# A change to a kernel

A Trainium2 kernel in raw Bass. Each change is traced through the code before it is run; then its result is given, and at the end why.

## The inputs

From the reference program:

~~~python
D_MODEL = 2048
BATCH = 1
SEQ = 256
DEPTH = 1
CHUNK = 64
EPS = 1e-6
GMLP_BLOCK = 128
GMLP_WIDTH = D_MODEL // 2
GMLP_GROUPS = 8
GMLP_GROUP_DIM = GMLP_WIDTH // GMLP_GROUPS
HEAD_DIM = 64
N_Q_HEADS = 16
N_KV_HEADS = 4
GQA_GROUP = N_Q_HEADS // N_KV_HEADS
WINDOW = 128
WINDOW_CHUNKS = WINDOW // CHUNK
Q_WIDTH = N_Q_HEADS * HEAD_DIM
KV_WIDTH = N_KV_HEADS * HEAD_DIM
N_BUCKETS = 32
MAX_DISTANCE = 128
D_FF = 4 * D_MODEL
CONV_WIDTH = 3
OFF_U = 0
OFF_V = OFF_U + GMLP_WIDTH
OFF_Q = OFF_V + GMLP_WIDTH
OFF_K = OFF_Q + Q_WIDTH
OFF_KV = OFF_K + KV_WIDTH
OFF_GA = OFF_KV + KV_WIDTH
OFF_GB = OFF_GA + D_MODEL
IN_COLS = OFF_GB + D_MODEL
kernel_name = "hybrid_gmlp_swa_sink_block"
_drawn_inputs = setup_inputs
def setup_inputs(seed: int = 0) -> dict:
    key = jax.random.key(seed)
    ks = jax.random.split(key, 20)
    f32 = jnp.float32
    nrm = lambda k, shp, sc: jax.random.normal(k, shp, f32) * sc
    return {
        "x": nrm(ks[0], (BATCH, SEQ, D_MODEL), 1.0),
        "ln_pre_mix": 1.0 + nrm(ks[1], (D_MODEL,), 0.05),
        "w_in": nrm(ks[2], (D_MODEL, IN_COLS), D_MODEL ** -0.5),
        "ln_v_g": 1.0 + nrm(ks[3], (GMLP_WIDTH,), 0.05),
        "ln_v_b": nrm(ks[4], (GMLP_WIDTH,), 0.02),
        "w_spatial": nrm(ks[5], (GMLP_GROUPS, GMLP_BLOCK, GMLP_BLOCK), GMLP_BLOCK ** -0.5),
        "b_spatial": 1.0 + nrm(ks[6], (GMLP_GROUPS, GMLP_BLOCK), 0.1),
        "rel_bias": nrm(ks[7], (N_BUCKETS, N_Q_HEADS), 0.2),
        "sinks": nrm(ks[8], (N_Q_HEADS,), 0.5),
        "w_a_out": nrm(ks[9], (GMLP_WIDTH, D_MODEL), GMLP_WIDTH ** -0.5),
        "w_b_out": nrm(ks[10], (Q_WIDTH, D_MODEL), Q_WIDTH ** -0.5),
        "w_o": nrm(ks[11], (D_MODEL, D_MODEL), D_MODEL ** -0.5),
        "ln_post_mix": 1.0 + nrm(ks[12], (D_MODEL,), 0.05),
        "ln_pre_ffn": 1.0 + nrm(ks[13], (D_MODEL,), 0.05),
        "w_up": nrm(ks[14], (D_MODEL, 2 * D_FF), D_MODEL ** -0.5),
        "conv_w": nrm(ks[15], (CONV_WIDTH, 2 * D_FF), CONV_WIDTH ** -0.5),
        "w_down": nrm(ks[16], (D_FF, D_MODEL), D_FF ** -0.5),
        "ln_post_ffn": 1.0 + nrm(ks[17], (D_MODEL,), 0.05),
    }
def setup_inputs(seed=0):
    import zlib
    import numpy as np
    out = dict(_drawn_inputs(seed))
    spreads = {}
    factors = {'ln_v_b': 5.617, 'sinks': 8.0}
    for name, (base, spread) in spreads.items():
        noise = np.random.default_rng([zlib.crc32(name.encode()), seed]).standard_normal(out[name].shape)
        drawn = base * np.exp(spread * noise) if base else spread * noise
        out[name] = __import__('jax').numpy.asarray(drawn.astype(out[name].dtype))
    for name, factor in factors.items():
        out[name] = (out[name] * factor).astype(out[name].dtype)
    return out
~~~

## The kernel

This version passes the check below. Parts that the changes do not touch are left out, as marked.

~~~python
import math
from contextlib import ExitStack
import concourse.bass as bass
from concourse import mybir
ALU = mybir.AluOpType
ACT = mybir.ActivationFunctionType
AX = mybir.AxisListType
F32 = mybir.dt.float32
F32R = mybir.dt.float32r
P = 128
S = 256
T = S // P
D = 2048
# ... lines 14 to 24 left out
FF = 4 * D
# ... lines 26 to 30 left out
UNIT = 2048
HALF = UNIT // 2
RAW = 4
RING = 4
GC = 256
# ... lines 36 to 42 left out
N_UP = N_WO + 2 * KD
N_DOWN = N_UP + 2 * 2 * 2 * FF // GC
# ... lines 45 to 52 left out
def block_program(nc, x, x_t, pre_gains, w_in, ln_v_g, ln_v_b, w_spatial, b_spatial, rel_bias, sinks, w_a_out, w_b_out,
# ... lines 54 to 60 left out
    with ExitStack() as ctx:
# ... lines 62 to 65 left out
        raw = sb("raw", [P, RAW, UNIT])
        w_hi = sb("w_hi", [P, RING, HALF], F32R)
        w_lo = sb("w_lo", [P, RING, HALF], F32R)
        actT = sb("actT", [P, KD, 2, S], F32R)
        xs = sb("xs", [P, RING, 2, S], F32R)
# ... lines 71 to 80 left out
        arena = sb("arena", [P, 24640])
# ... lines 82 to 123 left out
        ffT = region(4096, FF // P, S)
# ... lines 125 to 130 left out
        forms = actT[:].rearrange("p k a s -> p (k a s)")
        B1, B2, BT, BLK = 0, 512, 1536, 512
        b_hi, b_lo = forms[:, 0:7 * BLK], forms[:, 7 * BLK:14 * BLK]
        s_hi, s_lo = forms[:, 7168:7680], forms[:, 7680:8192]
# ... lines 135 to 138 left out
        u_hi, u_lo, ident_r = forms[:, 0:2048], forms[:, 2048:4096], forms[:, 4096:4096 + P]
        gain2 = region(22528, D)
        def given(unit):
            return ffT[:, unit.k:unit.k + 2, :].rearrange("p k s -> p (k s)")[:, P:4 * P]
# ... lines 143 to 148 left out
        raw_landed = [sem(f"raw_landed{i}") for i in range(RAW)]
# ... lines 150 to 162 left out
        hi_ready = sem("hi_ready")
        lo_ready = sem("lo_ready")
        half_used = sem("half_used")
# ... lines 166 to 175 left out
        sq_done = sem("sq_done")
# ... lines 177 to 215 left out
        ff_done = sem("ff_done")
        form_summed = sem("form_summed")
# ... lines 218 to 231 left out
        ROOT, RECIP = 32, 64
        MAX, TOP, SHIFT, SINKEXP, SUM, DEN, RDEN = range(7)
        ATT = (10, 9)
        SHIFTED = (6, 5)
# ... lines 236 to 259 stand in the diff
        CONV = 6
        YS = 3
        def head_at(i):
            return i // REP * REP + i % 2 * 2 + i % REP // 2
# ... lines 264 to 267 left out
        def _(sp):
            def load(m, slot, src):
                if not (isinstance(m, int) and m == 0):
                    sp.wait_ge(lo_ready, 8 * m + (2 * slot - 6))
                dst = raw[:, slot, :].rearrange("p (k c) -> p k c", k=src.shape[1])
                sp.dma_start(dst, src).then_inc(raw_landed[slot], 16)
# ... lines 274 to 276 left out
            def units_a(m, w, c0, c1):
                for s in range(RAW):
                    load(m, s, w[:, s % 2 * 8:s % 2 * 8 + 8, bass.ds((c0, c1)[s // 2], GC)])
            def units_b(m, w, i, c0):
                for s in range(RAW):
                    load(m, s, w[:, bass.ds(8 * i + 2 * s, 2), c0:c0 + SW])
            load_x(0)
            for c in range(2):
                sp.dma_start(raw[:, 0, c * 512:(c + 1) * 512], w_in[:, 0, OFF_V + c * 512:OFF_V + (c + 1) * 512])\
                  .then_inc(first_half_landed[c], 16)
            load_x(1)
            for c, landed in enumerate((second_half_landed, raw_landed[0])):
                sp.dma_start(raw[:, 0, HALF + c * 512:HALF + (c + 1) * 512],
                             w_in[:, 1, OFF_V + c * 512:OFF_V + (c + 1) * 512]).then_inc(landed, 16)
            for k, landed in ((2, third_half_landed), (3, raw_landed[1])):
                load_x(k)
                sp.dma_start(raw[:, 1, k % 2 * HALF:(k % 2 + 1) * HALF], w_in[:, k, OFF_V:OFF_V + SW]).then_inc(landed, 16)
# ... lines 294 to 297 left out
            for s in range(RAW):
# ... lines 299 to 309 left out
            for base, turns, off in ((N_QKV // 8, (QW + 2 * KVW) // (2 * GC), OFF_Q),
                                     (N_U // 8, GW // (2 * GC), 0), (N_GATE // 8, 2 * D // (2 * GC), OFF_GA)):
                with sp.Fori(0, turns) as i:
                    units_a(i + base, w_in, i * (2 * GC) + off, i * (2 * GC) + (off + GC))
            with sp.Fori(0, D // (2 * GC)) as i:
                for s in range(RAW):
# ... lines 316 to 319 left out
            for s in range(RAW):
                sp.wait_ge(lo_ready, N_UP + 2 * s - 6)
                both = w_up[:, 4 * s:4 * s + 4, :].rearrange("p k (g c) -> p g k c", g=2)[:, :, :, 0:GC]
                sp.dma_start(raw[:, s, :].rearrange("p (g k c) -> p g k c", g=2, k=4), both).then_inc(raw_landed[s], 16)
            with sp.Fori(1, FF // GC) as i:
                units_a(i + N_UP // 8, w_up, i * GC, i * GC + FF)
            for sweep in range(2):
                with sp.Fori(0, FF // P // 8) as i:
                    units_b(i + (N_DOWN // 8 + sweep * (FF // P // 8)), w_down, i, sweep * SW)
# ... lines 329 to 348 left out
        def _(act):
            def split(m, h, fresh=False, free=None):
                if fresh and h == 2:
                    act.wait_ge(third_half_landed, 16)
                else:
                    act.wait_ge(raw_landed[h // 2], 16 * m + 16)
                if not fresh:
                    act.wait_ge(half_used, 8 * m + (h - RING + 1 if free is None else free))
                act.activation(w_hi[:, h % RING, :], raw[:, h // 2, h % 2 * HALF:(h % 2 + 1) * HALF], ACT.Copy)\
                   .then_inc(hi_ready, 1)
            def split_xs(m, h, src, free=None):
                act.wait_ge(half_used, 8 * m + (h - RING + 1 if free is None else free))
                act.activation(xs[:, h % RING, 0, :], src, ACT.Copy)
                split(m, h, free=free)
            def copy_out(g, bank, used):
                act.wait_ge(half_used, used)
                if not (isinstance(g, int) and g == 0):
                    act.wait_ge(summed, g)
                act.activation(lo_part, ps[:, bank:bank + 2, S:2 * S], ACT.Copy).then_inc(copied, 1)
            def split_x(k):
# ... lines 369 to 371 left out
                act.activation(actT[:, k, 0, :], xT[:, k, :], ACT.Copy, scale=gvec[:, 0, k:k + 1]).then_inc(hi_split, 1)
            def split_rows(which, before, quarter):
                for k in range(4 * quarter, 4 * quarter + 4):
                    act.wait_ge(tr_done, before + k + 1)
                    act.activation(actT[:, k, 0, :], ps[:, 4 + k % 4, 0:S], ACT.Copy, scale=gvec[:, which, k:k + 1])\
                       .then_inc(hi_split, 1)
            def split_early(m, h):
                act.wait_ge(raw_landed[h // 2], 16 * m + 16)
                act.activation(early_hi[h], raw[:, h // 2, h % 2 * HALF:(h % 2 + 1) * HALF], ACT.Copy).then_inc(hi_ready, 1)
            def split_first_rows(which, before, t):
                tokens = slice(t * P, (t + 1) * P)
                for k in range(4):
                    act.wait_ge(tr_done, before + 4 * t + k + 1)
                    act.activation(actT[:, k, 0, tokens], ps[:, 4 + k, tokens], ACT.Copy, scale=gvec[:, which, k:k + 1])\
                       .then_inc(hi_split, 1)
            def square(src, junk, col, done_sem=None):
                act.activation(junk, src, ACT.Square, accum_out=stat[:, col:col + 1]).then_inc(sq_done, 1)
            def root(col, t, before):
                act.wait_ge(ms_done, before + t + 1)
# ... lines 391 to 397 left out
            for c, ready in enumerate((first_columns_ready, hi_ready)):
                act.wait_ge(first_half_landed[c], 16)
                act.activation(w_hi[:, 0, c * 512:(c + 1) * 512], raw[:, 0, c * 512:(c + 1) * 512], ACT.Copy).then_inc(ready, 1)
            for c, (landed, ready) in enumerate(((second_half_landed, first_columns_ready), (raw_landed[0], hi_ready))):
                act.wait_ge(landed, 16)
# ... lines 403 to 413 left out
            for h, k in ((0, 8), (1, 10), (2, 12), (3, 14), (4, None), (5, None), (6, None), (7, None)):
# ... lines 415 to 418 left out
                if h in (3, 4):
                    act.wait_ge(x_rows_landed, 16)
                    if h == 4:
                        act.wait_ge(sq_done, 1)
# ... lines 423 to 426 left out
            for i in range((N_U - N_QKV) // 8):
                m = i + N_QKV // 8
                for h in range(8):
                    split(m, h)
                    if i == 0 and h == 3:
                        for t in range(T):
                            act.wait_ge(rs_done, t + 1)
                            act.wait_ge(half_used, N_QKV)
# ... lines 435 to 441 left out
                    if i == 1 and h in (0, 1):
                        t = h
                        act.wait_ge(z_step, t + 1)
                        act.activation(xs[:, 2 * t:2 * t + 2, :, :], zv[:, t, :], ACT.Square,
                                       bias=stat[:, ZNEG + t:ZNEG + t + 1],
                                       accum_out=stat[:, LNV + t:LNV + t + 1]).then_inc(sq_done, 1)
# ... lines 448 to 475 left out
            act.activation(sink[:].rearrange("p (k a b) -> p k a b", a=2, b=2),
                           sink_nat[:].rearrange("p (k b a) -> p k a b", a=2, b=2), ACT.Copy).then_inc(sink_ready, 1)
# ... lines 478 to 483 left out
            def gate_turn(kv, n, first=False):
# ... lines 485 to 497 left out
                act.activation(w_st, wsT[:, j, :], ACT.Copy).then_inc(staged, 1)
# ... lines 499 to 510 left out
                act.activation(v_st, vband[:, 2 * n:2 * n + 2, bass.ds(kv * HD, HD)], ACT.Copy).then_inc(v_staged, 1)
# ... lines 512 to 515 left out
                act.activation(pT, ps[:, 5, :].rearrange("p (g q) -> p g q", g=REP), ACT.Copy).then_inc(p_cp, 1)
# ... lines 517 to 521 left out
            def y_turn(i, first=False):
                m = i + N_Y // 8
                g = 4 * i + G_Y
                for h in range(8):
                    if first and h in (1, 3):
# ... lines 527 to 531 left out
                        for q in range(2):
                            quarter = h // 2 * 2 + q
                            act.wait_ge(half_used, N_Y - 3 + quarter)
                            act.activation(actT[:, 4 * quarter:4 * quarter + 4, 0, :], branch_out[:, 4 * q:4 * q + 4, :],
                                           ACT.Copy).then_inc(br_hi, 1)
# ... lines 537 to 560 left out
            for sweep in range(2):
                for i in range(2):
                    m = N_WO // 8 + 2 * sweep + i
                    for h in range(8):
                        if sweep == 0 and i == 1 and h == 0:
                            act.wait_ge(y_step, YS * D // GC)
                        split_xs(m, h, gates[:, 8 * i + h, :])
# ... lines 568 to 571 left out
                        if sweep == 1 and i == 0 and h == 3:
                            act.wait_ge(half_used, 8 * m)
# ... lines 574 to 586 left out
            act.wait_ge(half_used, N_UP)
# ... lines 588 to 606 left out
            def gelu_of(it):
                act.wait_ge(conv_step, 2 * CONV * it + CONV)
                if not (isinstance(it, int) and it == 0):
                    act.wait_ge(ff_done, it)
# ... lines 611 to 621 left out
            with act.Fori(2, FF // GC) as it:
                up_turn(it)
            def round_given(unit):
                block = raw[:, unit.slot, :]
                act.wait_ge(raw_landed[unit.slot], unit.landed)
                act.wait_ge(half_used, unit.freed)
                act.activation(b_hi[:, B2:BT], block[:, 2 * BLK:4 * BLK], ACT.Copy).then_inc(form_hi, 1)
                act.activation(b_hi[:, B1:B2], block[:, 0:BLK], ACT.Copy).then_inc(form_hi, 1)
                act.activation(a_hi, given(unit), ACT.Copy).then_inc(form_hi, 1)
            def round_sums(sweep, unit):
                n = SUMS * unit.forms
                act.wait_ge(form_summed, n + 2)
                act.activation(b_hi[:, BT:BT + 2 * BLK], yn[sweep][:, 0, :], ACT.Copy).then_inc(form_hi, 1)
                act.wait_ge(form_summed, n + 6)
                act.activation(s_hi[:, 0:3 * P], s123, ACT.Copy)
# ... lines 637 to 662 stand in the diff
            def round_u():
                act.activation(ident_r, ident[:], ACT.Copy)
# ... lines 665 to 698 stand in the diff
            act.wait_ge(column0_done, 2)
            square(ps[:, 2, :], actT[:, 6, :, :].rearrange("p a s -> p (a s)"), SWEEP_FFN + T + 1)
            act.wait_ge(half_used, N_END)
            square(ps[:, 3, :], actT[:, 7, :, :].rearrange("p a s -> p (a s)"), LAST_SQ[1])
            root(FFN_OUT, 1, 4 * T)
        @block.vector
        def _(dve):
            def split(m, h):
                dve.wait_ge(hi_ready, 8 * m + (h + 1))
                dve.tensor_tensor(w_lo[:, h % RING, :], raw[:, h // 2, h % 2 * HALF:(h % 2 + 1) * HALF],
                                  w_hi[:, h % RING, :].bitcast(F32), ALU.subtract).then_inc(lo_ready, 1)
            def split_xs(m, h, src):
                dve.wait_ge(hi_ready, 8 * m + (h + 1))
                dve.tensor_tensor(xs[:, h % RING, 1, :], src, xs[:, h % RING, 0, :].bitcast(F32), ALU.subtract)
                split(m, h)
# ... lines 714 to 724 left out
            def recip(col, t, before):
                dve.wait_ge(rt_done, before + t + 1)
                dve.reciprocal(stat[:, RECIP + col + t:RECIP + col + t + 1], stat[:, ROOT + col + t:ROOT + col + t + 1])\
                   .then_inc(rs_done, 1)
                dve.wait_ge(rs_done, before + t + 1)
# ... lines 730 to 737 left out
            def split_rows(which, before, quarter):
                for k in range(4 * quarter, 4 * quarter + 4):
                    dve.wait_ge(hi_split, before + k + 1)
# ... lines 741 to 743 left out
            def split_early(m, h):
                dve.wait_ge(hi_ready, 8 * m + (h + 1))
                dve.tensor_tensor(early_lo[h], raw[:, h // 2, h % 2 * HALF:(h % 2 + 1) * HALF],
                                  early_hi[h].bitcast(F32), ALU.subtract).then_inc(lo_ready, 1)
            def split_first_rows(which, before, t):
                tokens = slice(t * P, (t + 1) * P)
                for k in range(4):
                    dve.wait_ge(hi_split, before + 4 * t + k + 1)
# ... lines 752 to 754 left out
            def total(col, sweep_col, t, sq_before):
                dve.wait_ge(sq_done, sq_before + T + t + 1)
# ... lines 757 to 776 left out
            for h, k in ((0, 8), (1, 10), (2, 12), (3, 14), (4, None), (5, None), (6, None), (7, None)):
# ... lines 778 to 781 left out
                if h == 4:
                    for t in range(T):
                        mean_square(MIX_IN, D, t, sq_done, t + 1)
# ... lines 785 to 795 left out
            for i in range((N_U - N_QKV) // 8):
                m = i + N_QKV // 8
                for h in range(8):
# ... lines 799 to 808 left out
                    if i == 1 and h == 4:
                        for t in range(T):
                            mean_square(LNV, GW, t, sq_done, T + t + 1)
# ... lines 812 to 918 left out
            def branch(g, bank, c, which, is_out=False):
                done = YS * c
# ... lines 921 to 925 left out
                else:
                    dve.wait_ge(y_step, done + 1)
# ... lines 928 to 930 left out
                    dve.wait_ge(y_step, done + 2)
# ... lines 932 to 970 left out
            for sweep in range(2):
                for i in range(2):
                    m = N_WO // 8 + 2 * sweep + i
                    for h in range(8):
# ... lines 975 to 980 left out
                        if sweep == 1 and i == 0 and h == 3:
                            dve.wait_ge(small["gain"], 16)
                            for t in range(T):
                                sweep_out(4, t, x1[:, t, 0:SW], gain[:, 0:SW], sq_done, 2 * T + t + 1)
# ... lines 985 to 1001 left out
            def first_columns_mean(sweep_col, i, sq_count, tot_count):
                dve.wait_ge(sq_done, sq_count)
# ... lines 1004 to 1008 left out
            def last_mean(col, i, sq_count, tot_count):
                dve.wait_ge(sq_done, sq_count)
# ... lines 1011 to 1018 left out
            sweep_out(0, 0, x1[:, 0, SW:D], gain[:, SW:D], sq_done, 3 * T + 1)
            residual(0, 0)
            first_columns_mean(SWEEP_MIX, 0, 4 * T, 2)
            last_out(0, x1[:, 1, SW:D], gain[:, SW:D], sq_done, 4 * T)
# ... lines 1023 to 1028 left out
            last_out(1, x1[:, 1, SW:D], gain[:, SW:D], sq_done, 4 * T + 1)
# ... lines 1030 to 1042 left out
            for t in range(T):
                mean_square(FFN_IN, D, t, sq_done, 4 * T + t + 2)
# ... lines 1045 to 1052 left out
            def conv(g, local, it, src, dst, tile0):
                done = CONV * local
# ... lines 1055 to 1062 left out
                for i in (1, 0):
                    for a in range(2):
                        dve.wait_ge(conv_step, done + (2 * (1 - i) + a + 1))
# ... lines 1066 to 1081 left out
            def value_half(it, first=False):
# ... lines 1083 to 1085 left out
                if not first:
                    dve.wait_ge(ff_done, it)
                conv(g, 2 * it + 1, it, vsum, cval, FF // P)
            def product(it):
                dve.wait_ge(gelu_done, it + 1)
                dve.wait_ge(conv_step, 2 * CONV * it + 2 * CONV)
                dve.tensor_tensor(ffT[:, bass.ds(2 * it, 2), :], gelu, cval, ALU.mult).then_inc(ff_done, 1)
# ... lines 1093 to 1099 left out
                        value_half(it - 1, first=second)
                    if h == 7:
                        gate_half(it)
                        product(it - 1)
            gate_half(0, first=True)
# ... lines 1105 to 1111 stand in the diff
                t13, t2, t4 = two(yn[sweep][:, 0, :]), yn[sweep][:, 1, 0:BLK], yn[sweep][:, 1, BLK:2 * BLK]
                b21, b22 = block[:, 2 * BLK:3 * BLK], block[:, 3 * BLK:4 * BLK]
# ... lines 1114 to 1120 stand in the diff
                dve.wait_ge(form_summed, n + 1)
                dve.tensor_tensor(s2, s1, a11, ALU.subtract).then_inc(form_summed, 1)
                dve.tensor_tensor(s3, a11, a21, ALU.subtract).then_inc(form_summed, 1)
                dve.wait_ge(form_summed, n + 2)
                dve.tensor_tensor(t2, b22, yn[sweep][:, 0, 0:BLK], ALU.subtract).then_inc(form_summed, 1)
                dve.wait_ge(form_summed, n + 3)
                dve.tensor_tensor(s4, a12, s2, ALU.subtract).then_inc(form_summed, 1)
                dve.wait_ge(form_summed, n + 5)
                dve.tensor_tensor(t4, b21, t2, ALU.subtract).then_inc(form_summed, 1)
            def rest(lo, full, hi):
                return dve.tensor_tensor(lo, full, hi.bitcast(F32), ALU.subtract)
            def rest_of_given(unit):
                n = HALVES_HI * unit.forms
                dve.wait_ge(form_hi, n + 1)
                rest(b_lo[:, B2:BT], raw[:, unit.slot, 2 * BLK:4 * BLK], b_hi[:, B2:BT]).then_inc(form_lo, 1)
                dve.wait_ge(form_hi, n + 2)
                rest(b_lo[:, B1:B2], raw[:, unit.slot, 0:BLK], b_hi[:, B1:B2]).then_inc(form_lo, 1)
                dve.wait_ge(form_hi, n + 3)
                rest(a_lo, given(unit), a_hi).then_inc(form_lo, 1)
            def rest_of_sums(sweep, unit):
                n = HALVES_HI * unit.forms
                dve.wait_ge(form_hi, n + 4)
                rest(b_lo[:, BT:BT + 2 * BLK], yn[sweep][:, 0, :], b_hi[:, BT:BT + 2 * BLK]).then_inc(form_lo, 1)
                dve.wait_ge(form_hi, n + 5)
                rest(s_lo[:, 0:3 * P], s123, s_hi[:, 0:3 * P])
                rest(s_lo[:, 3 * P:4 * P], s4, s_hi[:, 3 * P:4 * P]).then_inc(form_lo, 1)
# ... lines 1147 to 1173 stand in the diff
                dve.wait_ge(u_copied, sweep + 1)
                dve.tensor_tensor(u[:, 1, BLK:SW], p6, u[:, 1, 0:BLK], ALU.add).then_inc(u_summed, 1)
                dve.wait_ge(u_summed, 4 * sweep + 1)
                dve.tensor_tensor(u[:, 0, 0:BLK], p7, u[:, 1, BLK:SW], ALU.add).then_inc(u_summed, 1)
                dve.tensor_tensor(u[:, 1, BLK:SW], p5, u[:, 1, BLK:SW], ALU.add).then_inc(u_summed, 1)
                dve.wait_ge(u_summed, 4 * sweep + 2)
                dve.tensor_tensor(u[:, 0, BLK:SW], p5, u[:, 0, 0:BLK], ALU.add).then_inc(u_summed, 1)
            def rest_of_u():
                for t in range(T):
# ... lines 1183 to 1219 stand in the diff
                dve.scalar_tensor_tensor(out=part, in0=yn[sweep][:, t, c0:c1],
                                         scalar=stat[:, RECIP + FFN_OUT + t:RECIP + FFN_OUT + t + 1], in1=part,
                                         op0=ALU.mult, op1=ALU.add).then_inc(fin, 1)
            total(FFN_OUT, SWEEP_FFN, 0, 5 * T + 1)
            mean_square(FFN_OUT, D, 0, tot_done, 4)
            sweep_out(0, 0, yn[1][:, 0, :], gain2[:, SW:D], sq_done, 6 * T + 2)
# ... lines 1226 to 1229 left out
            last_out(0, yn[1][:, 1, :], gain2[:, SW:D], sq_done, 7 * T + 1)
            last_mean(FFN_OUT, 1, 7 * T + 2, 6)
            last_out(1, yn[1][:, 1, :], gain2[:, SW:D], sq_done, 7 * T + 2)
# ... lines 1233 to 1238 left out
        def _(pe):
            def by_hi(h, at, k, c, bank, start, stop):
                return pe.matmul(ps[:, bank + c, :], w_hi[:, h % RING, at:at + P],
                                 actT[:, k, :, :].rearrange("p a s -> p (a s)"), start=start, stop=stop)
            def by_lo(h, at, k, c, bank, start, stop):
                return pe.matmul(ps[:, bank + c, 0:S], w_lo[:, h % RING, at:at + P], actT[:, k, 0, :],
                                 start=start, stop=stop)
            def half_a(m, h, k0, bank, rows_before):
                early = h < EARLY
                hi, lo = (early_hi[h], early_lo[h]) if early else (w_hi[:, h % RING, :], w_lo[:, h % RING, :])
                pe.wait_ge(hi_ready, 8 * m + (h + 1))
# ... lines 1250 to 1254 left out
                pe.wait_ge(lo_ready, 8 * m + (h + 1))
# ... lines 1256 to 1259 left out
                ins.then_inc(half_used, 1)
            def wide_of_tile(m, h, t, columns, bank, rows_before):
                tokens = slice(t * P, (t + 1) * P)
                pe.wait_ge(hi_ready, 8 * m + (h + 1))
# ... lines 1264 to 1273 left out
            def narrow_early(m, h, columns, bank):
                pe.wait_ge(lo_ready, 8 * m + (h + 1))
# ... lines 1276 to 1280 left out
            def pair_a(m, h0, k0, k_first, k_last, bank, lo_first=False, branch_lo=False):
                def run_hi(signal):
                    for h in (h0, h0 + 1):
                        pe.wait_ge(hi_ready, 8 * m + (h + 1))
# ... lines 1285 to 1291 left out
                        if signal:
                            ins.then_inc(half_used, 1)
                def run_lo(signal):
                    for h in (h0, h0 + 1):
                        pe.wait_ge(lo_ready, 8 * m + (h + 1))
# ... lines 1297 to 1303 left out
                        if signal:
                            ins.then_inc(half_used, 1)
# ... lines 1306 to 1311 left out
            def half_b(ready, slot, bank, first, last):
                x_hi, x_lo = xs[:, slot, 0, :], xs[:, slot, 1, :]
                pe.wait_ge(lo_ready, ready)
                for t in range(T):
                    tokens = slice(t * P, (t + 1) * P)
                    for xpart, wpart in ((x_hi, w_hi), (x_hi, w_lo), (x_lo, w_hi)):
                        for c in range(2):
                            ins = pe.matmul(ps[:, bank + 2 * t + c, :], xpart[:, tokens],
                                            wpart[:, slot, c * 512:(c + 1) * 512],
                                            start=(first and xpart is x_hi and wpart is w_hi),
                                            stop=(last and xpart is x_lo))
                ins.then_inc(half_used, 1)
            def last_halves(m, between=None, products=None):
                def tile(t, h, columns):
                    tokens = slice(t * P, (t + 1) * P)
                    slot = h % RING
                    for a, wpart in ((0, w_hi), (0, w_lo), (1, w_hi)):
                        for c in columns:
                            ins = pe.matmul(ps[:, 2 * t + c, :], xs[:, slot, a, tokens],
                                            wpart[:, slot, c * 512:(c + 1) * 512], start=False, stop=(h == 7 and a == 1))
                    return ins
                for h in range(4, 8):
                    if products and h == 7:
                        products()
                    pe.wait_ge(lo_ready, 8 * m + (h + 1))
# ... lines 1337 to 1341 left out
                for h in range(4, 8):
                    tile(1, h, (1,)).then_inc(half_used, 1)
                    if between and h == 5:
                        between()
            def half_v(k):
                slot = k % RING
# ... lines 1348 to 1351 left out
                else:
                    pe.wait_ge(lo_split, k + 1)
                    pe.wait_ge(hi_ready, k + 1)
                for xpart, wpart in ((x_hi, w_hi), (x_lo, w_hi), (x_hi, w_lo)):
                    if wpart is w_lo:
                        pe.wait_ge(lo_ready, k + 1)
                    elif k < 2 and xpart is x_lo:
                        pe.wait_ge(lo_split, k + 1)
                    for c in range(2):
                        if k < 2 and c == 1 and xpart is x_hi and wpart is w_hi:
                            pe.wait_ge(hi_ready, k + 1)
# ... lines 1363 to 1367 left out
                ins.then_inc(half_used, 1)
# ... lines 1369 to 1420 left out
            def gate_turn(kv, n, first=False, last=False):
# ... lines 1422 to 1445 left out
                group_turn(j + N_GATE // 8, 2 * j + G_GATE, {1: scores, 5: turn_probs, 7: lambda: values(j)} if last else {1: scores, 5: turn_probs})
# ... lines 1447 to 1452 left out
            gate_turn(HKV - 1, 1, last=True)
# ... lines 1454 to 1461 left out
            def b_turn(m, bank, halves, first=False, last=False):
                for h in halves:
                    half_b(8 * m + (h + 1), h % RING, bank, first and h == 0, last and h == 7)
            for sweep in range(2):
# ... lines 1466 to 1469 left out
                b_turn(m, bank, range(8), first=True)
                b_turn(m + 1, bank, range(8) if sweep == 0 else range(4), last=True)
# ... lines 1472 to 1492 left out
            narrow_early(m, 0, (0, 1), 0).then_inc(half_used, 1)
# ... lines 1494 to 1496 left out
            narrow_early(m, 1, (1,), 2).then_inc(half_used, 1)
            for place in range(2, 8):
                half_a(m, place, place // 2 * 4, place % 2 * 2, KD + 4)
                if place in (2, 4):
                    turn_rows(place // 2 + 1)
            spread_rrow(4, 2)
            with pe.Fori(1, FF // GC) as it:
                group_turn(it + N_UP // 8, 2 * it + G_UP)
            turns = FF // P // 8
            def seven_products(unit, c_bank, p_bank):
# ... lines 1507 to 1512 left out
                def together(products):
                    for x_part, y_part in ((0, 0), (0, 1), (1, 0)):
                        for x, y, bank, alone in products:
                            ins = pe.matmul(ps[:, bank, :], x[x_part], y[y_part],
                                            start=(unit.first and alone and x_part + y_part == 0),
                                            stop=(unit.last and alone and x_part == 1))
# ... lines 1519 to 1526 left out
                pe.wait_ge(form_lo, HALVES_HI * unit.forms + 3)
                together((p1, p2))
                pe.wait_ge(form_lo, HALVES_HI * unit.forms + 5)
                together((p3, p5, p7))
                pe.wait_ge(lo_ready, unit.before + 2)
                together((p4, p6)).then_inc(half_used, 2)
            def add_products():
                pe.wait_ge(u_rest, T)
                for part in (u_hi, u_lo):
                    for bank in range(4):
# ... lines 1537 to 1558 stand in the diff
_OUTS = [((1, S, D), "float32")]
def bucket_onehot():
    import numpy as np
    rel = np.arange(REL) - (2 * CHUNK - 1)
    exact = BUCKETS // 4
# ... lines 1564 to 1568 left out
def kernel(**inputs):
# ... lines 1570 to 1577 left out
    laid["conv_w"] = inputs["conv_w"].reshape(3, 2 * FF // P, P).transpose(2, 0, 1)
# ... lines 1579 to 1591 left out
~~~

## The check

Each version is built for the chip and then run in the instruction-level simulator with its race detector on. The run must end, and the outputs must be finite and agree with the reference within bounds. A version can fail by a data race, a semaphore race, a deadlock, NaN or inf, wrong values, a read of memory that it has not written, or a refusal by the build. The simulator fills memory that was never written with NaN and refuses most reads of bytes that still belong to an earlier tile.

## Change 1, to the kernel above

~~~diff
--- before.py
+++ after.py
@@ -236,24 +236,27 @@
         XC = 512
         WARM_PASSES = 9
         SUMS, HALVES_HI = 7, 5
-        GROUPS = 5
-        SEVENS = [RAW + 5 * g + x for g in range(GROUPS) for x in (2, 4)]
-        LEFT = 2 * (RAW + 5 * GROUPS) - (FF // P - 8)
+        SEVENS = [(4, 6, 9, 11, 14, 16, 19, 21, 24, 26, 29), (4, 6, 8, 11, 13, 16, 18, 21, 23, 26, 28)]
+        COUNT = len(SEVENS[0])
+        MIDDLE = [range(RAW, SEVENS[sweep][-1] + 1) for sweep in range(2)]
+        LEFT = [range(SEVENS[sweep][-1] + 1, FF // P // 2) for sweep in range(2)]
         DONE = [N_DOWN + FF // P * sweep + 2 * u + j + 1
-                for sweep in range(2) for u in range(FF // P // 2) if u not in SEVENS for j in range(2)]
+                for sweep in range(2) for u in range(FF // P // 2) if u not in SEVENS[sweep] for j in range(2)]
         class Unit:
             def __init__(self, sweep, u):
                 self.k = 2 * u
                 self.before = N_DOWN + FF // P * sweep + 2 * u
                 self.slot = u % RAW
                 self.landed = 16 * (self.before // 2 // RAW + 1)
-                sevens = [x for x in SEVENS if x < u]
-                self.forms = len(SEVENS) * sweep + len(sevens)
-                self.place = (FF // P - 2 * len(SEVENS)) * sweep + 2 * (u - len(sevens))
-                self.freed = N_DOWN + FF // P * sweep + 2 * (sevens[-1] + 1 if sevens else SEVENS[0] - 2)
-                self.first = u == SEVENS[0]
-                self.last = u == SEVENS[-1]
-        SEVENS_DONE = [Unit(sweep, SEVENS[-1]).before + 2 for sweep in range(2)]
+                sevens = [x for x in SEVENS[sweep] if x < u]
+                self.forms = COUNT * sweep + len(sevens)
+                self.place = (FF // P - 2 * COUNT) * sweep + 2 * (u - len(sevens))
+                self.freed = N_DOWN + FF // P * sweep + 2 * (sevens[-1] + 1 if sevens else 0)
+                self.seven = u in SEVENS[sweep]
+                self.first = u == SEVENS[sweep][0]
+                self.last = u == SEVENS[sweep][-1]
+                self.early_sums = u == SEVENS[sweep][0] or self.seven and u - 2 not in SEVENS[sweep]
+        SEVENS_DONE = [Unit(sweep, SEVENS[sweep][-1]).before + 2 for sweep in range(2)]
         def free_at(sweep, h):
             place = Unit(sweep, h // 2).place + h % 2
             return DONE[place - RING] if place >= RING else N_DOWN + place - RING + 1
@@ -637,26 +640,23 @@
                 act.activation(s_hi[:, 3 * P:4 * P], s4, ACT.Copy).then_inc(form_hi, 1)
                 act.wait_ge(form_summed, n + 7)
                 act.activation(b_hi[:, BT + 2 * BLK:BT + 4 * BLK], yn[sweep][:, 1, :], ACT.Copy).then_inc(hi_ready, 2)
-            def down_unit(sweep, unit):
-                for j in range(2):
-                    slot = (unit.place + j) % RING
-                    act.wait_ge(half_used, free_at(sweep, unit.k + j))
-                    act.activation(xs[:, slot, 0, :], ffT[:, unit.k + j, :], ACT.Copy)
-                    act.wait_ge(raw_landed[unit.slot], unit.landed)
-                    act.activation(w_hi[:, slot, :], raw[:, unit.slot, j * HALF:(j + 1) * HALF], ACT.Copy).then_inc(hi_ready, 1)
-            def down_group(sweep, g):
-                o1, o2, s1, o3, s2 = (Unit(sweep, RAW + 5 * g + x) for x in range(5))
-                down_unit(sweep, o1)
-                if s1.first:
-                    round_given(s1)
-                    down_unit(sweep, o2)
-                else:
-                    down_unit(sweep, o2)
-                    round_given(s1)
-                round_sums(sweep, s1)
-                down_unit(sweep, o3)
-                round_given(s2)
-                round_sums(sweep, s2)
+            def down_half(sweep, unit, j):
+                slot = (unit.place + j) % RING
+                act.wait_ge(half_used, free_at(sweep, unit.k + j))
+                act.activation(xs[:, slot, 0, :], ffT[:, unit.k + j, :], ACT.Copy)
+                act.wait_ge(raw_landed[unit.slot], unit.landed)
+                act.activation(w_hi[:, slot, :], raw[:, unit.slot, j * HALF:(j + 1) * HALF], ACT.Copy).then_inc(hi_ready, 1)
+            def down_middle(sweep):
+                if sweep == 1:
+                    act.wait_ge(sq_done, 6 * T + 1)
+                for u in MIDDLE[sweep]:
+                    unit = Unit(sweep, u)
+                    if unit.seven:
+                        round_given(unit)
+                        round_sums(sweep, unit)
+                    else:
+                        down_half(sweep, unit, 0)
+                        down_half(sweep, unit, 1)
             def copy_p1(sweep, used):
                 act.wait_ge(half_used, used)
                 act.activation(yn[sweep][:, 1, 0:BLK], ps[:, 4 * sweep, :], ACT.Copy).then_inc(u_copied, 1)
@@ -665,34 +665,38 @@
                 act.wait_ge(u_summed, 8)
                 for t in range(T):
                     act.activation(u_hi[:, t * SW:(t + 1) * SW], yn[1][:, t, :], ACT.Copy).then_inc(u_rounded, 1)
-            def down_turn(sweep, i, first=False, last=False):
-                m = i + (N_DOWN // 8 + sweep * (FF // P // 8))
+            def opening(sweep):
                 if sweep == 0:
-                    act.wait_ge(ff_done, 4 * i + 4)
-                for h in range(LEFT if last else 0, 8):
-                    if last and h == 6:
-                        copy_p1(sweep, SEVENS_DONE[sweep])
-                    split_xs(m, h, ffT[:, 8 * i + h, :], free=free_at(sweep, 8 * i + h) - 8 * m)
-                    if last and sweep == 1 and h == 6:
-                        round_u()
-                    if first and sweep == 0 and h == 3:
+                    act.wait_ge(ff_done, 4)
+                for h in range(8):
+                    down_half(sweep, Unit(sweep, h // 2), h % 2)
+                    if sweep == 0 and h == 3:
                         copy_out(G_END - 1, 2, N_DOWN)
                         gelu_of(FF // GC - 1)
-                    if first and sweep == 1 and h == 3:
+                    if sweep == 1 and h == 3:
                         for t in range(T):
                             act.wait_ge(c_summed, t + 1)
                             square(yn[0][:, t, :], actT[:, 2 * t:2 * t + 2, :, :], SWEEP_FFN + t)
-            turns = FF // P // 8
-            down_turn(0, 0, first=True)
+            def closing(sweep):
+                for u in LEFT[sweep]:
+                    unit = Unit(sweep, u)
+                    for j in range(2):
+                        if sweep == 0 and (u, j) == (LEFT[0][-1], 1):
+                            copy_p1(0, SEVENS_DONE[0])
+                        if sweep == 1 and (u, j) == (LEFT[1][-1], 0):
+                            copy_p1(1, SEVENS_DONE[1])
+                        down_half(sweep, unit, j)
+                        if sweep == 1 and (u, j) == (LEFT[1][-1], 0):
+                            round_u()
+            opening(0)
             act.wait_ge(ff_done, FF // GC)
             act.dma_start(gain2, ln_post_ffn.partition_broadcast(P)).then_inc(small["gain2"], 16)
             for sweep in range(2):
                 if sweep == 1:
                     load_root_table(2)
-                    down_turn(1, 0, first=True)
-                for g in range(GROUPS):
-                    down_group(sweep, g)
-                down_turn(sweep, turns - 1, last=True)
+                    opening(1)
+                down_middle(sweep)
+                closing(sweep)
             act.wait_ge(tile0_done, 2)
             square(ps[:, 0:2, :], actT[:, 4:6, :, :], SWEEP_FFN + T)
             root(FFN_OUT, 0, 4 * T)
@@ -1105,7 +1109,7 @@
             up_turn(1, second=True)
             with dve.Fori(2, FF // GC) as it:
                 up_turn(it)
-            def sum_forms(sweep, unit):
+            def sum_forms(sweep, unit, done):
                 n = SUMS * unit.forms
                 block = raw[:, unit.slot, :]
                 quarters = block.rearrange("p (a b c) -> p a b c", a=2, b=2)
@@ -1114,7 +1118,7 @@
                 a11, a21 = ffT[:, unit.k, P:S], ffT[:, unit.k, 0:P]
                 a12, a22 = ffT[:, unit.k + 1, P:S], ffT[:, unit.k + 1, 0:P]
                 s1, s2, s3 = (s123[:, q * P:(q + 1) * P] for q in range(3))
-                dve.wait_ge(lo_ready, unit.before - 2)
+                dve.wait_ge(lo_ready, done)
                 dve.wait_ge(raw_landed[unit.slot], unit.landed)
                 dve.tensor_tensor(s1, a21, a22, ALU.add).then_inc(form_summed, 1)
                 dve.tensor_tensor(t13, quarters[:, :, 1, :], quarters[:, 0, :, :], ALU.subtract).then_inc(form_summed, 1)
@@ -1147,27 +1151,24 @@
                 dve.wait_ge(hi_ready, unit.before + 2)
                 rest(b_lo[:, BT + 2 * BLK:BT + 4 * BLK], yn[sweep][:, 1, :], b_hi[:, BT + 2 * BLK:BT + 4 * BLK])\
                     .then_inc(lo_ready, 2)
-            def down_unit(sweep, unit):
-                for j in range(2):
-                    slot = (unit.place + j) % RING
-                    dve.wait_ge(hi_ready, unit.before + j + 1)
-                    rest(xs[:, slot, 1, :], ffT[:, unit.k + j, :], xs[:, slot, 0, :])
-                    rest(w_lo[:, slot, :], raw[:, unit.slot, j * HALF:(j + 1) * HALF], w_hi[:, slot, :]).then_inc(lo_ready, 1)
-            def down_group(sweep, g):
-                o1, o2, s1, o3, s2 = (Unit(sweep, RAW + 5 * g + x) for x in range(5))
-                down_unit(sweep, o1)
-                sum_forms(sweep, s1)
-                if s1.first:
-                    rest_of_given(s1)
-                    down_unit(sweep, o2)
-                else:
-                    down_unit(sweep, o2)
-                    rest_of_given(s1)
-                rest_of_sums(sweep, s1)
-                down_unit(sweep, o3)
-                sum_forms(sweep, s2)
-                rest_of_given(s2)
-                rest_of_sums(sweep, s2)
+            def down_half(unit, j):
+                slot = (unit.place + j) % RING
+                dve.wait_ge(hi_ready, unit.before + j + 1)
+                rest(xs[:, slot, 1, :], ffT[:, unit.k + j, :], xs[:, slot, 0, :])
+                rest(w_lo[:, slot, :], raw[:, unit.slot, j * HALF:(j + 1) * HALF], w_hi[:, slot, :]).then_inc(lo_ready, 1)
+            def down_middle(sweep):
+                for u in MIDDLE[sweep]:
+                    unit, after = Unit(sweep, u), Unit(sweep, u + 1)
+                    if unit.seven:
+                        if not unit.early_sums:
+                            sum_forms(sweep, unit, unit.before)
+                        rest_of_given(unit)
+                        rest_of_sums(sweep, unit)
+                    else:
+                        if after.early_sums:
+                            sum_forms(sweep, after, unit.before)
+                        down_half(unit, 0)
+                        down_half(unit, 1)
             def sum_products(sweep):
                 u = yn[sweep]
                 p5, p6, p7 = (ps[:, 4 * sweep + q, :] for q in (1, 2, 3))
@@ -1183,37 +1184,46 @@
                     dve.wait_ge(u_rounded, t + 1)
                     dve.tensor_tensor(u_lo[:, t * SW:(t + 1) * SW], yn[1][:, t, :],
                                       u_hi[:, t * SW:(t + 1) * SW].bitcast(F32), ALU.subtract).then_inc(u_rest, 1)
-            def down_turn(sweep, i, first=False, last=False):
-                m = i + (N_DOWN // 8 + sweep * (FF // P // 8))
-                for h in range(LEFT if last else 0, 8):
-                    if last and h == 6:
-                        sum_products(sweep)
-                    split_xs(m, h, ffT[:, 8 * i + h, :])
-                    if last and sweep == 1 and h == 6:
-                        rest_of_u()
-                    if first and sweep == 0 and h == 3:
+            def opening(sweep):
+                for h in range(8):
+                    unit = Unit(sweep, h // 2)
+                    if sweep == 0 and h == 7:
+                        sum_forms(0, Unit(0, RAW), unit.before + 1)
+                    down_half(unit, h % 2)
+                    if sweep == 1 and h == 7:
+                        sum_forms(1, Unit(1, RAW), unit.before + 2)
+                    if sweep == 0 and h == 3:
                         value_half(FF // GC - 1)
                         product(FF // GC - 1)
-                    if first and sweep == 1 and h == 3:
+                    if sweep == 1 and h == 3:
                         dve.wait_ge(half_used, N_DOWN + FF // P)
                         dve.wait_ge(u_summed, 4)
                         for t in range(T):
                             dve.tensor_tensor(two(yn[0][:, t, :]), ps[:, 4 + 2 * t:6 + 2 * t, :], two(yn[0][:, t, :]),
                                               ALU.add).then_inc(c_summed, 1)
-                    if first and sweep == 1 and h == 5:
+                    if sweep == 1 and h == 5:
                         dve.wait_ge(small["gain2"], 16)
                         for t in range(T):
                             dve.wait_ge(sq_done, 5 * T + t + 2)
                             dve.tensor_tensor(yn[0][:, t, :], yn[0][:, t, :], gain2[:, 0:SW], ALU.mult).then_inc(sw_out, 1)
-            turns = FF // P // 8
-            down_turn(0, 0, first=True)
+            def closing(sweep):
+                for u in LEFT[sweep]:
+                    unit = Unit(sweep, u)
+                    for j in range(2):
+                        if sweep == 0 and (u, j) == (LEFT[0][-1], 1):
+                            sum_products(0)
+                        if sweep == 1 and (u, j) == (LEFT[1][-1], 0):
+                            sum_products(1)
+                        down_half(unit, j)
+                        if sweep == 1 and (u, j) == (LEFT[1][-1], 0):
+                            rest_of_u()
+            opening(0)
             dve.wait_ge(ff_done, FF // GC)
             for sweep in range(2):
                 if sweep == 1:
-                    down_turn(1, 0, first=True)
-                for g in range(GROUPS):
-                    down_group(sweep, g)
-                down_turn(sweep, turns - 1, last=True)
+                    opening(1)
+                down_middle(sweep)
+                closing(sweep)
             def result(t, sweep, outs, c0=0, c1=SW):
                 dve.wait_ge(sw_out, outs)
                 part = x1[:, t, sweep * SW + c0:sweep * SW + c1]
@@ -1537,22 +1547,26 @@
                         pe.matmul(ps[:, bank, :], ident_r, part[:, bank * BLK:(bank + 1) * BLK], start=False, stop=False)
             for sweep in range(2):
                 bank, p_bank = 4 - 4 * sweep, 4 * sweep
-                m = N_DOWN // 8 + sweep * turns
+                def ordinary(unit, j, first=False, last=False):
+                    half_b(unit.before + j + 1, (unit.place + j) % RING, bank, first, last)
                 if sweep == 1:
                     pe.wait_ge(u_summed, 4)
-                b_turn(m, bank, range(8), first=True)
+                for h in range(8):
+                    ordinary(Unit(sweep, h // 2), h % 2, first=h == 0)
                 if sweep == 0:
                     pe.wait_ge(summed, G_END)
                 else:
                     pe.wait_ge(c_summed, T)
-                for u in range(RAW, RAW + 5 * GROUPS):
+                for u in MIDDLE[sweep]:
                     unit = Unit(sweep, u)
-                    if u in SEVENS:
+                    if unit.seven:
                         seven_products(unit, bank, p_bank)
                     else:
-                        for j in range(2):
-                            half_b(unit.before + j + 1, (unit.place + j) % RING, bank, False, False)
-                b_turn(m + turns - 1, bank, range(LEFT, 8) if sweep == 0 else range(LEFT, 4), last=True)
+                        ordinary(unit, 0)
+                        ordinary(unit, 1)
+                for u in LEFT[sweep] if sweep == 0 else LEFT[sweep][:-2]:
+                    for j in range(2):
+                        ordinary(Unit(sweep, u), j, last=(u, j) == (LEFT[sweep][-1], 1))
             last_halves(N_END // 8 - 1, products=add_products)
 _INS = ["x", "x_t", "pre_gains", "w_in", "ln_v_g", "ln_v_b", "w_spatial", "b_spatial", "rel_bias", "sinks", "w_a_out",
         "w_b_out", "w_o", "ln_post_mix", "w_up", "conv_w", "w_down", "ln_post_ffn"]
~~~

### Trace

1. Hunks in diff order.
 - Constants: `SEVENS` becomes one tuple of 11 per sweep. `COUNT`, `MIDDLE`, `LEFT` (now ranges) and `early_sums` appear, and `DONE`, `forms`, `place` and `freed` are recomputed.
 - ACT: `down_half`, `down_middle`, `opening` and `closing` replace `down_unit`, `down_group` and `down_turn`. They touch xs, w_hi, forms (aliasing actT), hi_ready and sq_done.
 - DVE: `sum_forms` takes `done`. The same regrouping touches xs lo, w_lo, b_lo, yn, s123 and s4.
 - PE: `ordinary` replaces `b_turn` for the down product; banks are `bank` and `p_bank`.

2. Counts. FF//P = 64, so there are 32 units per sweep. Sweep 0 sevens are 4,6,9,11,14,16,19,21,24,26,29, giving MIDDLE 4..29 and LEFT 30,31. Sweep 1 sevens are 4,6,8,11,13,16,18,21,23,26,28, giving MIDDLE 4..28 and LEFT 29,30,31. Ordinary halves per sweep are 2*(32-11) = 42, which equals `FF // P - 2 * COUNT`, so DONE is indexed correctly by `place`.

3. Do ring slots still meet `last_halves`, which uses `slot = h % RING`? Sweep 1 starts at place 42, so unit 0 takes slots 2,3 instead of 0,1. ACT, DVE and PE all use `(unit.place + j) % RING`. Unit 30 has place 42+2*(30-11) = 80, slots 0,1; unit 31 has 82, slots 2,3. Those are the slots for h = 4..7. The parity works out.

4. Slot reuse. Sweep 0 unit 0 has place 0 and waits for N_DOWN-3, the up phase's use of slot 0. Unit 5 has place 8 and waits on DONE[4], unit 2's first half. Sweep 1 unit 0 waits on DONE[38], and place 38 is unit 30 (2*(30-11) = 38). Unit 31 of sweep 1, place 82, waits on DONE[78], unit 29. PE runs 29 as ordinary through `LEFT[sweep][:-2]` before `last_halves`. The wait can be met, and DVE's writes of xs lo and w_lo follow hi_ready.

5. Raw slots. `load` waits for `8 * m + (2 * slot - 6)`, which for unit u is base+2u-6, the lo_ready value after unit u-4. All units now run in ascending order on ACT and DVE, and a seven adds 2 to lo_ready only after its last raw read. `landed` for unit 4 is 16*(N_DOWN/8+2), the second load of slot 0 counted from N_DOWN. The early read of unit u+1 needs base+2u-4, already posted when DVE reaches unit u.

6. Is `sum_forms` called exactly once per seven? Unit 4 is early and is called in `opening` in both sweeps. Sweep 0: 9,14,19,24,29 are early, called at 8,13,18,23,28, all ordinary; 6,11,16,21,26 are called in place. Sweep 1: 11,16,21,26 are early, at 10,15,20,25; 6,8,13,18,23,28 are in place. That is 11 calls each, in ascending order, so `n = SUMS * unit.forms` matches.

7. Early sums overwrite yn and s123. For unit 9 the wait is lo_ready at unit 8's before, covering unit 6's `rest_of_sums`. That waited for `hi_ready, unit.before + 2`, posted by ACT after its own reads of yn and s4. Readers on both engines are finished.

8. Sweep 0's first `sum_forms` moved ahead of `dve.wait_ge(ff_done, FF // GC)`. Could it read unfinished ffT or overwrite product scratch? It reads ffT tiles 8 and 9, written by product(4); `value_half(31)` waits `ff_done, it` = 31. Its `done` is N_DOWN+7, posted by half 6, which follows product(31) issued at h == 3. VectorE is strict FIFO per the Trainium skill's TensorE page on queue depths, but its VectorE page says the drain alone does not make a read-after-write safe; here the semaphore wait supplies the completion. product(31) itself waited `gelu_done`. Addresses of yn and gelu are left out, but the wait covers either layout as far as DVE's own earlier work goes.

9. `freed` for the first seven drops from base+8 to base+0. In sweep 0, half_used at N_DOWN means the up matmuls have finished with actT. In sweep 1, N_DOWN+64 means all products of sweep 0 are done. The other writer of actT in sweep 1 ahead of the first seven is `square(yn[0][:, t, :], actT[:, 2 * t:2 * t + 2, :, :], ...)`, on forms 0..2047, inside b_hi. The old base+8 value ordered it indirectly: DVE waited on sq_done at h == 5, then posted lo_ready, which PE needed. That path has gone, and `act.wait_ge(sq_done, 6 * T + 1)` takes its place. 6T+1 = 13, and DVE's waits for those squares are 5T+t+2 = 12 and 13. The value is the second square.

10. PSUM. Sweep 0 sevens start banks 0..3 after `pe.wait_ge(summed, G_END)`, still placed before the middle loop. Sweep 1 sevens start banks 4..7 after `c_summed, T`; the sweep's ordinary banks 0..3 start after `u_summed, 4`. Does starting at unit 4 open C too late? `first=h == 0` starts all four C banks, eight halves earlier. The Trainium skill's PSUM page has the start clear the bank's bits; the C and P groups lie in different banks, so neither clears the other.

11. Deadlock hunt at unit 4. DVE posts seven form_summed counts before `rest_of_given`. ACT posts three form_hi and then waits form_summed n+2..n+7; DVE then waits form_hi n+4, n+5 and hi_ready. Neither waits on a later step of the other. Unit 6's `freed` is base+10, PE's two counts for unit 4, which need only lo_ready base+10. The chain advances.

12. Closing. Sweep 0: ACT `copy_p1(0, SEVENS_DONE[0])` and DVE `sum_products(0)` both stand at (31,1); half_used base+60 needs unit 29 only. Sweep 1: both stand at (31,0), followed by `round_u` and `rest_of_u`, before half 7. PE's `add_products` runs at h == 7, needing u_rest, which precedes (31,1) on both engines. u_hi overwrites b_hi after ACT waited for unit 28's products. `stop` falls on (31,1) in sweep 0 and in `last_halves` in sweep 1.

13. Numbers and legality. The same seven-product identity serves one more unit per sweep, with hi/lo splits kept; instruction forms and operands are unchanged. `forms` runs 0..21 and the five-count steps match. The interior of `seven_products` is partly left out; the diff leaves it untouched.

14. Weighing. No fault appeared. The riskiest access is ACT's first b_hi write in sweep 1 over the square's junk, closed by `act.wait_ge(sq_done, 6 * T + 1)`; next is the early sum in sweep 0, closed by the N_DOWN+7 wait. The remaining risk is in region overlaps on unprinted lines. The forecast is a pass.

Verdict before the run: it passes the check (chance of passing: 86 in 100).

### Result

The version passed the check.

## Why change 1 passed

A near version failed with a data race:

~~~text
RaceCondition: Single-core race (core 0)
WRITE(arena) without proper synchronization with prior op READ(arena) which is Activation instruction #943, but this WRITE is only synchronized with Activation instructions through #942.
Prior Instruction I-1880 : ACT Activation wait:S[half_used]>=508 out=[dt.float32r@xs_set+512:[[2048, 128], [1, 256]]] in=[dt.float32@arena_set+5888:[[24640, 128], [1, 256]], 0, 1, 0] func=ActivationFunctionType.Copy 
[cut]
~~~

From that version to this one:

~~~diff
--- before.py
+++ after.py
@@ -1188,7 +1188,9 @@
                 for h in range(8):
                     unit = Unit(sweep, h // 2)
-                    if h == 7:
-                        sum_forms(sweep, Unit(sweep, RAW), unit.before + 1)
+                    if sweep == 0 and h == 7:
+                        sum_forms(0, Unit(0, RAW), unit.before + 1)
                     down_half(unit, h % 2)
+                    if sweep == 1 and h == 7:
+                        sum_forms(1, Unit(1, RAW), unit.before + 2)
                     if sweep == 0 and h == 3:
                         value_half(FF // GC - 1)
~~~

The most delicate move is sweep 1's first `sum_forms`, now inside `opening`. It writes `yn[1]`, and in the near version nothing ordered that after ACT's read of the opening's last `ffT` tile. The version holds by code order. For `h == 7`, `down_half` runs first and waits `hi_ready` at `unit.before + 2`. ACT posts that count on the `w_hi` copy, after its `xs` copy of `ffT` tile 7. Only then comes `sum_forms(1, Unit(1, RAW), unit.before + 2)`, which also waits `lo_ready` for DVE's own reads.

The near version called it before half 7 with `unit.before + 1`. Its message names the ACT read: `arena_set+5888` is 4096 + 7 * 256, tile 7, and `xs_set+512` is slot 1, which is place 49 in sweep 1 (sweep 0 would use slot 3). DVE was ordered only through ACT #942; the read is #943.

The writing instruction is not named. Likely it is a form written into `yn[1]`, whose 2048 elements equal eight `ffT` tiles; that layout is not printed. `yn[0]`, `s123` and `s4` are written in sweep 0, and sweep 1 reads all of `ffT` afterwards, so they cannot lie over it. Sweep 0 may therefore keep the earlier call.

On a chip. No chip run of this version is shown, and a pass in the simulator leaves that open.

The trace in hindsight. The forecast was right. Recounted and correct: 42 ordinary halves, 11 calls of `sum_forms` per sweep, places 80 and 82, freed base+10 for unit 6, `sq_done` 13, and 22 seven-units in all.

The gap is in steps 6 to 8. Step 6 notes that unit 4 is "called in `opening` in both sweeps", but step 8 examines only sweep 0, and the sweep 1 call is never set against ACT's read of tile 7. Step 14 therefore names a different riskiest access. Steps 8, 13 and 14 lean on layout or product lines left out. The pass settles step 14's doubt about region overlaps in the simulator only, including sweep 0's call after N_DOWN+7.

To carry over. When work that overwrites reused memory is moved earlier in a loop that differs per sweep, check each sweep's call against the other engine's last read of those bytes, and that the awaited count is posted after that read.
